# Decode-token path of the last tile: state read-out through a selection matmul, and split single-pass key-value products

A Trainium2 kernel in raw Bass, reviewed for correctness before it was run.

## The reference

~~~python
import jax, jax.numpy as jnp
from jax import lax
import numpy as np
D_MODEL = 1024
BATCH = 1
SEQ = 2048
DEPTH = 1
DEC_BATCH = 8
DEC_SEQ = 4
PAST_LEN = 16384
PAGE_SIZE = 128
W_A = D_MODEL // 2
HGRN_EXPAND = 128
H_A = W_A // HGRN_EXPAND
DK = HGRN_EXPAND
DV = W_A // H_A
CHUNK = 32
W_B = D_MODEL // 2
POOL_WINDOWS = (2, 4, 8, 16)
N_POOL_GROUPS = len(POOL_WINDOWS)
G_B = W_B // N_POOL_GROUPS
POOL_BUF = max(POOL_WINDOWS) - 1
D_IN = 4 * W_A + 2 * W_B + 2 * D_MODEL
EPS = 1e-6
kernel_name = 'hgrn2_pool_gated_hybrid_step'
def _rmsnorm(x, g):
    x32 = x.astype(jnp.float32)
    y = x32 * lax.rsqrt(jnp.mean(x32 * x32, axis=-1, keepdims=True) + EPS)
    return (y * g.astype(jnp.float32)).astype(x.dtype)
def _hgrn2_chunked(q, k, v, logf, s0):
    B, T, H, _ = q.shape
    C = CHUNK if T >= CHUNK else T
    n = -(-T // C)
    pad = n * C - T
    def to_chunks(a):
        a = jnp.pad(a, ((0, 0), (0, pad), (0, 0), (0, 0)))
        return a.reshape(B, n, C, H, a.shape[-1]).transpose(1, 0, 3, 2, 4)
    qc, kc, vc, gc = to_chunks(q), to_chunks(k), to_chunks(v), to_chunks(logf)
    causal = jnp.tril(jnp.ones((C, C), dtype=bool))
    def step(S, blk):
        qb, kb, vb, gb = blk
        b = jnp.cumsum(gb, axis=2)
        ref = b[:, :, C // 2:C // 2 + 1]
        b_last = b[:, :, C - 1:C]
        scores = jnp.einsum('bhtd,bhsd->bhts', qb * jnp.exp(b - ref), kb * jnp.exp(ref - b))
        scores = jnp.where(causal, scores, 0.0)
        o = (jnp.einsum('bhts,bhsv->bhtv', scores, vb)
             + jnp.einsum('bhtd,bhdv->bhtv', qb * jnp.exp(b), S))
        S = (jnp.exp(b_last[:, :, 0])[..., None] * S
             + jnp.einsum('bhsd,bhsv->bhdv', kb * jnp.exp(b_last - b), vb))
        return S, o
    S, o = lax.scan(step, s0, (qc, kc, vc, gc))
    o = o.transpose(1, 0, 3, 2, 4).reshape(B, n * C, H, -1)[:, :T]
    return o, S
def _multiscale_pool(u, buf, pos0):
    B, T, _ = u.shape
    u32 = u.astype(jnp.float32)
    ext = jnp.concatenate([buf.astype(jnp.float32), u32], axis=1)
    cs = jnp.concatenate([jnp.zeros((B, 1, W_B), jnp.float32), jnp.cumsum(ext, axis=1)], axis=1)
    pos = pos0 + jnp.arange(T)
    outs = []
    for gi, w in enumerate(POOL_WINDOWS):
        lo, hi = gi * G_B, (gi + 1) * G_B
        s = cs[:, POOL_BUF + 1:POOL_BUF + 1 + T, lo:hi] - cs[:, POOL_BUF + 1 - w:POOL_BUF + 1 - w + T, lo:hi]
        cnt = jnp.minimum(pos + 1, w).astype(jnp.float32)
        outs.append(s / cnt[None, :, None])
    return jnp.concatenate(outs, axis=-1) - u32
def _layer(x, s0, buf0, pos0, lb, norm_g, w_in, hgrn_norm_g, w_proj_a, w_pool, pool_scale, w_proj_b, w_out):
    B, T, _ = x.shape
    dt = x.dtype
    h = _rmsnorm(x, norm_g)
    z = h @ w_in
    q, f, i, g_a, u, g_b, m_a, m_b = jnp.split(
        z, np.cumsum([W_A, W_A, W_A, W_A, W_B, W_B, D_MODEL]).tolist(), axis=-1)
    fgate = lb + (1.0 - lb) * jax.nn.sigmoid(f.astype(jnp.float32))
    logf = jnp.log(fgate)
    kin = 1.0 - fgate
    qf = jax.nn.silu(q.astype(jnp.float32)) * (DK ** -0.5)
    hd = lambda a: a.reshape(B, T, H_A, -1)
    o, s_new = _hgrn2_chunked(hd(qf), hd(kin), hd(i.astype(jnp.float32)), hd(logf), s0)
    o = _rmsnorm(o, hgrn_norm_g) * jax.nn.silu(hd(g_a.astype(jnp.float32)))
    y_a = o.reshape(B, T, W_A).astype(dt) @ w_proj_a
    pooled = _multiscale_pool(u, buf0, pos0).reshape(B, T, N_POOL_GROUPS, G_B)
    mixed = jnp.einsum('btgc,gcd->btgd', pooled, w_pool.astype(jnp.float32)).reshape(B, T, W_B)
    yb = mixed * pool_scale.astype(jnp.float32) * jax.nn.silu(g_b.astype(jnp.float32))
    y_b = yb.astype(dt) @ w_proj_b
    merged = jax.nn.sigmoid(m_a) * y_a + jax.nn.sigmoid(m_b) * y_b
    out = x + merged @ w_out
    new_buf = jnp.concatenate([buf0.astype(dt), u], axis=1)[:, -POOL_BUF:]
    return out, s_new, new_buf
def setup_inputs(seed: int = 0) -> dict:
    key = jax.random.key(seed)
    ks = jax.random.split(key, 14)
    nrm = lambda k, s: jax.random.normal(k, s, jnp.float32)
    return {
        'x_prompt': nrm(ks[0], (BATCH, SEQ, D_MODEL)),
        'x_sample': nrm(ks[1], (DEC_BATCH, DEC_SEQ, D_MODEL)),
        'state_hgrn': 0.5 * nrm(ks[2], (DEPTH, DEC_BATCH, H_A, DK, DV)),
        'state_pool': nrm(ks[3], (DEPTH, DEC_BATCH, POOL_BUF, W_B)),
        'norm_g': 1.0 + 0.02 * nrm(ks[4], (DEPTH, D_MODEL)),
        'w_in': nrm(ks[5], (DEPTH, D_MODEL, D_IN)) * D_MODEL ** -0.5,
        'lb_logits': 0.1 * nrm(ks[6], (DEPTH + 1, W_A)),
        'hgrn_norm_g': 1.0 + 0.02 * nrm(ks[7], (DEPTH, DV)),
        'w_proj_a': nrm(ks[8], (DEPTH, W_A, D_MODEL)) * W_A ** -0.5,
        'w_pool': nrm(ks[9], (DEPTH, N_POOL_GROUPS, G_B, G_B)) * G_B ** -0.5,
        'pool_scale': 1.0 + 0.1 * nrm(ks[10], (DEPTH, W_B)),
        'w_proj_b': nrm(ks[11], (DEPTH, W_B, D_MODEL)) * W_B ** -0.5,
        'w_out': nrm(ks[12], (DEPTH, D_MODEL, D_MODEL)) * D_MODEL ** -0.5,
        'final_norm_g': 1.0 + 0.02 * nrm(ks[13], (D_MODEL,)),
    }
def reference(x_prompt, x_sample, state_hgrn, state_pool, norm_g, w_in, lb_logits, hgrn_norm_g,
              w_proj_a, w_pool, pool_scale, w_proj_b, w_out, final_norm_g):
    lbs = jnp.cumsum(jax.nn.softmax(lb_logits.astype(jnp.float32), axis=0), axis=0)
    yp, ys = x_prompt, x_sample
    hp, pp, hs, ps = [], [], [], []
    for l in range(DEPTH):
        s0p = jnp.zeros((BATCH, H_A, DK, DV), jnp.float32)
        b0p = jnp.zeros((BATCH, POOL_BUF, W_B), x_prompt.dtype)
        yp, s_p, b_p = _layer(yp, s0p, b0p, 0, lbs[l], norm_g[l], w_in[l], hgrn_norm_g[l],
                              w_proj_a[l], w_pool[l], pool_scale[l], w_proj_b[l], w_out[l])
        ys, s_s, b_s = _layer(ys, state_hgrn[l].astype(jnp.float32), state_pool[l], PAST_LEN, lbs[l],
                              norm_g[l], w_in[l], hgrn_norm_g[l], w_proj_a[l], w_pool[l],
                              pool_scale[l], w_proj_b[l], w_out[l])
        hp.append(s_p.astype(state_hgrn.dtype)); pp.append(b_p.astype(state_pool.dtype))
        hs.append(s_s.astype(state_hgrn.dtype)); ps.append(b_s.astype(state_pool.dtype))
    y_prompt = _rmsnorm(yp, final_norm_g)
    y_sample = _rmsnorm(ys, final_norm_g)
    return (y_prompt, y_sample, jnp.stack(hp), jnp.stack(pp), jnp.stack(hs), jnp.stack(ps))
_drawn_inputs = setup_inputs
def setup_inputs(seed=0):
    import zlib
    import numpy as np
    out = dict(_drawn_inputs(seed))
    spreads = {}
    factors = {}
    for name, (base, spread) in spreads.items():
        noise = np.random.default_rng([zlib.crc32(name.encode()), seed]).standard_normal(out[name].shape)
        drawn = base * np.exp(spread * noise) if base else spread * noise
        out[name] = __import__('jax').numpy.asarray(drawn.astype(out[name].dtype))
    for name, factor in factors.items():
        out[name] = (out[name] * factor).astype(out[name].dtype)
    return out
~~~

## The kernel before

This version passed the check below.

Parts that the change does not touch are left out, as marked.

~~~python
from contextlib import ExitStack
import numpy as np
import concourse.bass as bass
from concourse import mybir
F32 = mybir.dt.float32
F32R = mybir.dt.float32r
U32 = mybir.dt.uint32
ALU = mybir.AluOpType
ACT = mybir.ActivationFunctionType
P = 128
D = 1024
KD = D // P
SEQ = 2048
NB, NT = 8, 4
SAMPLE = NB * NT
T = 416
TILES = (SEQ + SAMPLE) // T
H = 4
G = 4
CHUNK = 32
NG = 3
PT = T - SAMPLE
BUF = 15
WINDOWS = (2, 4, 8, 16)
EPS = 1e-6
QSCALE = float(P) ** -0.5
RAW = 2
RING = 4
AHEAD = RING - 1
EARLY = 4
WARM = 4
FIRST = EARLY + 2
UNITS = [(kind, h) for h in range(H) for kind in "fqig"]
# ... lines 34 to 39 left out
NU = len(UNITS)
SLOT = {u: s for s, u in enumerate(UNITS)}
ACCS = []
for _kind, _i in UNITS:
    ACCS += [("ya", _i), ("yb", _i)] if _kind == "y" else [(_kind, _i)]
NA = len(ACCS)
ACC = {a: n for n, a in enumerate(ACCS)}
NZ = 4
LAST_ACC = [ACC[("yb", i)] if kind == "y" else ACC[(kind, i)] for kind, i in UNITS]
MIX_SLOT = {22: 0, 23: 1, 25: 2, 26: 3}
MEANS_SPLIT = {19 + 2 * g: g for g in range(G)}
XSQ_SLOT = {28 + 2 * k: k for k in range(KD)}
XNORM = 46
H_SLOT = {47 + k: k for k in range(KD)}
SCALED = [(kind, i) for kind, i in UNITS if kind in ("f", "q", "g", "b", "ma", "mb")]
# ... lines 55 to 61 left out
        if _s == 4 * _h + 9:
            B5_USES.append(("o", _h))
    if _s == XNORM:
        B4_USES.append(("xssq", 0))
B5_USES.append(("yssq", 0))
C_NG, C_GN, C_PS, C_FG, C_LB = 0, 8, 9, 13, 21
C_N = 29
Y_ORDER = [k for _, k in sorted([(4 * h + 13, h) for h in range(H)]
                                + [(s + 0.5, 4 + g) for s, g in MIX_SLOT.items()])]
MASKS = 26
ZEROED = 9
LN_EXP = "natural_log_exp_and_others"
LB_STEPS = 8
KJ = 4
DQ, DG, DR0, DR1, DK, C_FAC = 0, 4, 5, 8, 10, 14
POOL_OUT = 3
RC_FIRST = G + 1
YNORM = 4
def step_kernel(nc, xT, w_all, consts, w_pool, s_in, buf_in, yT, sp_out, pp_out, ss_out, ps_out):
    with ExitStack() as ctx:
        start = (int(nc.sbuf_base) + 63) // 64 * 64
        top = [start]
        def put(name, shape, dt=F32, at=None, parts=P):
            size = 4 * int(np.prod(shape))
            if at is None:
                at = top[0]
                top[0] += (size + 31) // 32 * 32
            return nc.alloc_sbuf_tensor_at(name, [parts, *shape], dt, offset=at)
        def region(size):
            at = top[0]
            top[0] += (size + 31) // 32 * 32
            return at
        B = 4 * T
        BS = (B + 255) // 256 * 256
# ... lines 96 to 104 left out
        pads = [h_at + k * BS + B for k in range(2 * KD)]
        def pad(name, shape):
            assert 4 * int(np.prod(shape)) <= BS - B
            return put(name, shape, F32, pads.pop())
# ... lines 109 to 152 left out
        sqh_at = region(B)
        sqh = put("sqh", [T], F32R, sqh_at)
        sql = {n: put(f"sql_{n}", [T], F32R, at) for n, at in (("head", hg[names.index("osq")]), ("x", xacc_at),
                                                               ("y", r3 + 6 * B))}
        xrs = xsq[0]
        xr_at = region(KD * B)
        xres = put("xres", [KD, T], F32, xr_at)
        s0 = [put(f"s0_{i}", [NB, P], F32, at) for i, at in enumerate((r3 + 4 * 4 * P, xr_at))]
        snew = [put(f"snew{i}", [NB, P], F32, at) for i, at in enumerate((r3 + 4 * B, xr_at + 4 * NB * P))]
        ktm = put("ktm", [4, P])
        vtm = put("vtm", [4, P])
        vms_at = region(2 * 4 * 4 * P)
        vms = [put(f"vms{i}", [4, P], F32, vms_at + 4 * 4 * P * i) for i in range(2)]
        xrs0 = put("xrs0", [T], F32, vms_at)
        wraw0 = [put(f"wraw0_{i}", [D], F32, xr_at + 4 * D * i) for i in range(EARLY - RAW)]
        kj_at = top[0]
        qr0 = put("qr0", [NG, 3, CHUNK])
        qr1 = put("qr1", [NG, 2, CHUNK])
        kj4 = put("kj4", [NG, 4, CHUNK])
        q4 = [put(f"q4_{i}", [NG, 4, CHUNK]) for i in range(2)]
        wph, wplo = put("wph", [G, P], F32R, kj_at), put("wplo", [G, P], F32R, kj_at + 4 * G * P)
        assert kj_at + 8 * G * P <= top[0]
# ... lines 175 to 182 left out
        EXT = BUF + T
# ... lines 184 to 188 left out
        pbs = put("pbs", [NB, BUF + NT], F32, xsq_at + exts_size + pas_size)
        assert exts_size + 2 * pas_size <= 3 * B
        wpl = put("wpl", [G, P])
        cst = pad("cst", [C_N])
        smask = put("smask", [T])
        smask_s = pad("smask_s", [SAMPLE])
        cmask = put("cmask", [NG, P])
        cmask_s = pad("cmask_s", [NB, NT])
        bmask = pad("bmask", [NB])
        ones = put("ones", [P], F32, sqh_at)
        ones_r = put("ones_r", [P], F32R)
        ident = put("ident", [P])
        lb = pad("lb", [8, H])
        eps_t = pad("eps_t", [1])
        rc = put("rc", [G, BUF])
        ptmp = pad("ptmp", [BUF])
        assert top[0] <= nc.sbuf_usable_end, (top[0], nc.sbuf_usable_end)
        lb0, oml, noml = lb[:, 0], lb[:, 1], lb[:, 2]
        Z = [ctx.enter_context(nc.psum_tensor(f"Z{i}", [P, 512], F32)) for i in range(NZ)]
        B4, B5, B6, B7 = [ctx.enter_context(nc.psum_tensor(f"B{i}", [P, 512], F32)) for i in range(4, 8)]
        def sem(name):
            return ctx.enter_context(nc.semaphore(name))
# ... lines 211 to 229 left out
        h32_made, hlo_made, y_made, vms_made = sem("h32_made"), sem("hlo_made"), sem("y_made"), sem("vms_made")
        lb_made, zeroed, ptmp_made = sem("lb_made"), sem("zeroed"), sem("ptmp_made")
        wph_made, wplo_made, pmh_made, pml_made = sem("wph_made"), sem("wplo_made"), sem("pmh_made"), sem("pml_made")
        x0_summed, gained, scaled = sem("x0_summed"), sem("gained"), sem("scaled")
        kj_made, dq_made, ktm_made, vtm_made = sem("kj_made"), sem("dq_made"), sem("ktm_made"), sem("vtm_made")
        ssplit, xsplit, ysplit = sem("ssplit"), sem("xsplit"), sem("ysplit")
        ssplit_hi, xsplit_hi, ysplit_hi = sem("ssplit_hi"), sem("xsplit_hi"), sem("ysplit_hi")
        k_made, win_made, merged = sem("k_made"), sem("win_made"), sem("merged")
        xacc_made, yacc_made, masks = sem("xacc_made"), sem("yacc_made"), sem("masks")
        y_made_pool = sem("y_made_pool")
        z_read = [sem(f"z_read{i}") for i in range(NZ)]
        b4_read, b5_read = sem("b4_read"), sem("b5_read")
        def first(t):
            return isinstance(t, int) and t == 0
        def rows(g, j):
            r = 3 - j if g == 1 else j
            return slice(r * CHUNK, (r + 1) * CHUNK)
        def nth(t, per, i):
            return t * per + (i + 1)
# ... lines 249 to 280 left out
        def _(sp):
# ... lines 282 to 294 left out
            def tile(t, last):
                for s in range(NU):
# ... lines 297 to 305 left out
                    if s == 6 and last:
                        sp.wait_ge(ysplit, t)
                        sp.dma_start(s0[0][:], s_in[0]).then_inc(s0_landed[0], 16)
                        sp.wait_ge(h32_made, (TILES - 1) * KD)
                        sp.dma_start(exts[:, :, :, 0:BUF], buf_in).then_inc(buf_landed, 16)
# ... lines 311 to 326 left out
                if last:
                    sp.dma_start(sp_out, carry[:]).then_inc(ends_stored, 16)
                    sp.wait_ge(ybm_made, nth(t, G, G - 1))
                    sp.dma_start(pp_out, ext[:, :, PT:PT + BUF]).then_inc(ends_stored, 16)
                    sp.dma_start(ps_out, exts[:, :, :, NT:NT + BUF]).then_inc(ends_stored, 16)
                    parts = [(POOL_OUT, POOL_OUT + 2), (0, 2), (POOL_OUT + 2, KD - 1), (KD - 1, KD), (2, POOL_OUT)]
                    for lo, hi in parts:
                        if hi <= POOL_OUT:
                            sp.wait_ge(y_made_pool, hi)
                        else:
                            sp.wait_ge(y_made, t * KD + hi - POOL_OUT)
                        sp.dma_start(yT[t, :, lo:hi, :], xres[:, lo:hi, :]).then_inc(y_stored, 16)
                    sp.wait_ge(ends_stored, 48)
                    sp.wait_ge(snew_stored, 16 * H)
# ... lines 341 to 349 left out
        def _(pe):
# ... lines 351 to 355 left out
            def small(t, last, s):
                for h in range(H):
# ... lines 358 to 362 left out
                    if s == base + 6:
# ... lines 364 to 366 left out
                        elif last:
                            pe.wait_ge(s_made, s_value(t, last, h - 1, NG + NB - 1))
                        else:
                            pe.wait_ge(s_made, s_value(t, last, h - 1, 3))
                        transposes(B6, vt, tv_done, vt)
                    if s == base + 7:
# ... lines 373 to 377 left out
                        else:
                            pe.wait_ge(ktm_made, nth(t, H, h - 1))
                        transposes(B7, kj4[:].rearrange("p g j n -> p (g j n)"), tk_done, e4)
                        pe.wait_ge(q_made, nth(t, 3 * H, 3 * h + 1))
# ... lines 382 to 386 left out
                            for j in range(3):
                                at = g * P + j * CHUNK
                                pe.matmul(B4[rows(g, j), at + CHUNK:(g + 1) * P], e4[:, at:at + CHUNK],
                                          after[j], start=True, stop=True)
                            for j in (3, 0, 1, 2):
                                c = slice(g * P + j * CHUNK, g * P + (j + 1) * CHUNK)
                                pe.matmul(B4[rows(g, j), c], e2[:, c], e1[:, c], start=True, stop=True)
                        pe.matmul(B4[0:SAMPLE, PT:T], e2[:, PT:T], e1[:, PT:T], start=True,
                                  stop=True).then_inc(sc_done, 1)
                    if s == base + 8:
                        pe.wait_ge(ktm_made, nth(t, H, h))
                        pe.wait_ge(vtm_made, nth(t, H, h))
                        for g in range(NG):
                            mm = pe.matmul(B6[:, g * P:(g + 1) * P], ktm[:, g, :], vtm[:, g, :], start=True, stop=True)
                        if not last:
                            mm = pe.matmul(B6[:, 3 * P:4 * P], ktm[:, 3, :], vtm[:, 3, :], start=True, stop=True)
                        mm.then_inc(p_done, 1)
                        if last:
                            pe.wait_ge(vms_made, 2 * h + 1)
                            sample_products(B7, vms[0])
                    if s == base + 9:
                        outputs(t, last, h)
# ... lines 409 to 412 left out
                if s in MIX_SLOT:
# ... lines 414 to 416 left out
                    if g == 1:
                        pe.wait_ge(ktm_made, nth(t, H, H - 1))
                    if g < 2:
                        pe.wait_ge(s_made, s_value(t, last, H - 1, NG + NB - 1 if last else 3))
                    else:
                        pe.wait_ge(ybm_made, nth(t, G, g - 2))
                    three((B6, B7)[g % 2][:, 0:T], (wph[:, g, :], wplo[:, g, :]),
                          (pooled_hi[g % 2][:], pooled_lo[g % 2][:]), True, True).then_inc(mix_done, 1)
                if s == XNORM and not last:
                    pe.wait_ge(b4_read, b4_done(t, "xssq", 0) - 1)
                    pe.wait_ge(xsplit, t + 1)
                    sum_squares(B4, "x").then_inc(xssq_done, 1)
                if s == YNORM and not first(t):
                    y_squares(t - 1, False)
            def transposes(bank, src, done, rest):
                for g in range(NG):
                    pe.transpose(bank[:, g * P:(g + 1) * P], src[:, g * P:(g + 1) * P], ident[:])
                pe.transpose(bank[0:SAMPLE, 3 * P:4 * P], rest[:, PT:T], ident[:]).then_inc(done, 1)
            def sample_products(bank, v):
                pe.matmul(bank[:], ktm[:, 3, :], v[:], start=True, stop=True).then_inc(p_done, 1)
            def y_squares(t, last):
                pe.wait_ge(ysplit, t + 1)
                pe.wait_ge(b5_read, b5_done(t, "yssq", 0) - 1)
                mm = sum_squares(B5, "y", not last)
                if last:
                    pe.wait_ge(ysq_made, nth(t, KD, KD - 1))
                    mm = pe.matmul(B5[:, 0:T], ones_r[:].bitcast(F32), ysq[(KD - 1) % 2][:], start=False, stop=True)
                mm.then_inc(yssq_done, 1)
            def sum_squares(bank, what, final=True):
                pe.matmul(bank[:, 0:T], ones_r[:], sqh[:], start=True, stop=False)
                return pe.matmul(bank[:, 0:T], ones_r[:], sql[what][:], start=False, stop=final)
            def outputs(t, last, h):
# ... lines 449 to 459 left out
                pe.wait_ge(q_made, nth(t, 3 * H, 3 * h + 2))
                for g in range(NG):
                    pe.matmul(B5[:, g * P:(g + 1) * P], s_all[:, g, :],
                              q4[h % 2][:, g].rearrange("p j n -> p (j n)"), start=False, stop=False,
                              skip_group_check=True)
                if not last:
                    mm = pe.matmul(B5[:, PT:T], s_all[:, 3, :], q2[h % 2][:, PT:T], start=False, stop=True,
                                   skip_group_check=True)
                if last:
                    pe.wait_ge(s0_landed[h % 2], 16 * (h // 2 + 1))
                    for b in range(NB):
                        c = PT + b * NT
                        mm = pe.matmul(B5[:, c:c + NT], s0[h % 2][:, b, :], q2[h % 2][:, c:c + NT],
                                       start=False, stop=(b == NB - 1), skip_group_check=True)
                mm.then_inc(o_done, 1)
            def product(t, s, acc, blocks):
                opened(t, acc)
                out = Z[ACC[acc] % NZ][:, 0:T]
                for i, (k, hi, lo, ready, value) in enumerate(blocks):
                    if ready is not None:
                        pe.wait_ge(ready, value)
                    mm = part(s, out, k, hi, lo, i == 0, i == len(blocks) - 1)
                mm.then_inc(acc_done, 1)
            def opened(t, acc):
                n = ACC[acc]
                pe.wait_ge(z_read[n % NZ], t * (NA // NZ) + n // NZ)
            def part(s, out, k, hi, lo, first, final):
                c = slice(k * P, (k + 1) * P)
                return three(out, (whi[s % RING][:, c], wlo[s % RING][:, c]), (hi[:], lo[:]), first, final)
            def tile(t, last):
                for s, (kind, i) in enumerate(UNITS):
                    if first(t) and s == 6:
                        pe.wait_ge(masks, MASKS)
                    small(t, last, s)
                    if first(t) and s < 3:
# ... lines 495 to 505 left out
                    elif kind == "out" and i < 2:
                        if i == 0:
# ... lines 508 to 515 left out
                            for u in range(2):
                                part(s + u, Z[ACC[("out", u)] % NZ][:, 0:T], KD - 1, mhi[KD - 1], mlo[KD - 1], False,
                                     True).then_inc(acc_done, 1)
                    elif kind == "out":
                        product(t, s, (kind, i), [(k, mhi[k], mlo[k], None, None) for k in range(KD)])
# ... lines 521 to 526 left out
            def first_unit():
                out = Z[0][:, 0:T]
                pe.wait_ge(whi_made, 1)
                for k in range(KD):
# ... lines 531 to 535 left out
                    if k:
                        first_low(out, k - 1, False)
                first_low(out, KD - 1, True).then_inc(acc_done, 1)
            def late_low(u):
                out = Z[u][:, 0:T]
# ... lines 541 to 568 left out
        def _(act):
            def split(t, n):
                raw_landed(act, t, n)
                act.activation(whi[n % RING][:], raw(t, n)[:], ACT.Copy).then_inc(whi_made, 1)
            def x_square(t, k):
                if k == 0:
# ... lines 575 to 577 left out
                act.activation(xacc[:] if k == 0 else xsq[k % 2][:], xin[:, k, :],
                               ACT.Square).then_inc(xsq_made, 1)
            def x_norm(value, out):
                act.wait_ge(xssq_done, value)
                act.activation(out[:], B4[:, 0:T], ACT.Ln, bias=eps_t[:], scale=1.0 / D).then_inc(b4_read, 1)
            def x_norm_exp(value, b4_value, out):
                act.wait_ge(b4_read, b4_value)
                act.activation(out[:], out[:], ACT.Exp, scale=-0.5).then_inc(xrs_made, 1)
            def h_hi(value, k):
                act.wait_ge(h32_made, (value - 2) * KD + k + 1)
                act.activation(hhi[k][:], h32[k % 2][:], ACT.Copy).then_inc(hhi_made, 1)
            def sigmoid(t, kind, i, out, done):
                if first(t):
# ... lines 591 to 610 left out
            def tile(t, last):
                for s in range(NU):
# ... lines 613 to 617 left out
                    for h in range(H):
# ... lines 619 to 622 left out
                        if s == 4 * h + 3 and not first(t):
# ... lines 624 to 627 left out
                            act.activation(v[:, 1, ::-1], zv[:, 1], ACT.Copy)
                            act.activation(vt[:, PT:T], z[:, PT:T], ACT.Copy).then_inc(z_sem("i", h), 1)
                        if s == 4 * h + 4:
                            sigmoid(t, "g", h, ga[h % 3], sg_made)
                        if s == 4 * h + 6:
                            act.wait_ge(tv_done, nth(t, H, h))
                            act.activation(vtm[:, 0:3, :], B6[:, 0:3 * P].rearrange("p (g v) -> p g v", v=P), ACT.Copy)
                            act.activation(vtm[0:SAMPLE, 3, :], B6[0:SAMPLE, 3 * P:4 * P],
                                           ACT.Copy).then_inc(vtm_made, 1)
                        if s == 4 * h + 9:
                            act.wait_ge(o_done, nth(t, H, h))
                            act.activation(osq[:], B5[:, 0:T], ACT.Square).then_inc(osq_made, 1)
                            act.activation(o_sb[:], B5[:, 0:T], ACT.Copy).then_inc(b5_read, 1)
                        if s == 4 * h + 13:
                            act.wait_ge(og_made, nth(t, H, h))
                            act.activation(yhi[h][:], og[h % 2][:], ACT.Copy).then_inc(yhi_made, 1)
                    if s % 4 == 0 and 4 <= s <= 24:
                        act.preload_act_table_set(LN_EXP)
                        if s <= 16:
# ... lines 647 to 651 left out
                    for g in range(G):
                        if s == 17 + 2 * g and not first(t):
# ... lines 654 to 656 left out
                            if last:
                                act.activation(ext[:, g, BUF:BUF + PT], z[:, 0:PT], ACT.Copy)
                                act.activation(exts[:, g, :, BUF:BUF + NT],
                                               z[:, PT:T].rearrange("p (b n) -> p b n", n=NT),
                                               ACT.Copy).then_inc(z_sem("u", g), 1)
                            else:
                                act.activation(ext[:, g, BUF:EXT], z[:, 0:T], ACT.Copy).then_inc(z_sem("u", g), 1)
                        if s == 18 + 2 * g:
                            if g == 3:
                                act.wait_ge(ylo_made, nth(t, 8, Y_ORDER.index(4)))
                            sigmoid(t, "b", g, bg[g % 3], sb_made)
                    if s == 20:
                        if first(t):
                            act.wait_ge(wpl_landed, 16)
                        act.wait_ge(sc_done, nth(t, H, H - 1))
                        act.activation(wph[:], wpl[:], ACT.Copy).then_inc(wph_made, 1)
                    if s in MEANS_SPLIT:
                        g = MEANS_SPLIT[s]
# ... lines 675 to 677 left out
                        if g >= 2:
                            act.wait_ge(mix_done, nth(t, G, g - 2))
                        act.activation(pooled_hi[g % 2][:], pooled[g % 2][:], ACT.Copy).then_inc(pmh_made, 1)
                    if s in MIX_SLOT:
                        g = MIX_SLOT[s]
                        act.wait_ge(ybm_made, nth(t, G, g))
                        act.activation(yhi[4 + g][:], bg[g % 3][:], ACT.Copy).then_inc(yhi_made, 1)
                    kind, j = UNITS[s - 1] if s else (None, 0)
                    if kind == "ma":
# ... lines 687 to 695 left out
                    if kind == "y":
                        act.wait_ge(merged, nth(t, KD, j))
                        act.activation(mhi[j][:], mA[j % 2][:], ACT.Copy).then_inc(mhi_made, 1)
                    if s in H_SLOT and not last:
                        h_hi(t + 2, H_SLOT[s])
# ... lines 701 to 706 left out
            def y_norm(t):
                act.wait_ge(yssq_done, t + 1)
                act.activation(yrs[:], B5[:, 0:T], ACT.Ln, bias=eps_t[:], scale=1.0 / D).then_inc(b5_read, 1)
                act.wait_ge(b5_read, b5_done(t, "yssq", 0))
                act.activation(yrs[:], yrs[:], ACT.Exp, scale=-0.5).then_inc(yrs_made, 1)
# ... lines 712 to 752 left out
        def _(dve):
# ... lines 754 to 770 left out
            def gated(t, kind, i, out, made, scalar):
                dve.wait_ge(made, nth(t, 4, i))
                dve.scalar_tensor_tensor(out=out[:], in0=z_bank(kind, i)[:, 0:T], scalar=scalar, in1=out[:],
                                         op0=ALU.mult, op1=ALU.mult).then_inc(z_sem(kind, i), 1)
            def sums(t, last, h):
                dve.wait_ge(logf_made, nth(t, H, h))
                parts = [(0, PT, CHUNK, smask[:, 0:PT]), (PT, T, NT, smask_s[:])] if last else [(0, T, CHUNK, smask[:])]
                for lo, hi, n, mask in parts:
                    ins = dve.tensor_tensor_scan(bc[:, lo:hi], mask, logf[:, lo:hi], 0.0, ALU.mult, ALU.add)
                ins.then_inc(b_made, 1)
                dve.wait_ge(b_made, nth(t, H, h))
                for out, at, sign in ((dd, 0, 1), (dl, 1, -1)):
                    for lo, hi, n, _ in parts:
# ... lines 784 to 788 left out
                        ins = dve.tensor_tensor(o, a, b, ALU.subtract)
                    ins.then_inc(d_made, 1)
            def queries(t, h):
                dve.wait_ge(z_sem("q", h), z_done(t, "q", h))
                dve.wait_ge(exp_made, nth(t, 4 * H, 4 * h))
                dve.tensor_tensor(q2[h % 2][:], qf[h % 2][:], e3[h % 2][:], ALU.mult).then_inc(q_made, 1)
                dve.wait_ge(exp_made, nth(t, 4 * H, 4 * h + 1))
                dve.tensor_tensor(e1[:], qf[h % 2][:], e1[:], ALU.mult).then_inc(q_made, 1)
                d = chunk_decay(h)
                for at, src in ((DQ + 1, d), (DR0 + 1, d[:, :, 1:3]), (DR1 + 1, d[:, :, 2:3]), (DK + 1, d[:, :, 3:0:-1])):
                    dve.tensor_copy(fac[:, :, at:at + src.shape[2]], src).then_inc(dq_made, 1)
                dve.wait_ge(dq_made, nth(t, 5 * H, 5 * h + 3))
                dve.tensor_tensor_scan(dec[:].rearrange("p g j -> p (g j)"), fac[:].rearrange("p g j -> p (g j)"),
# ... lines 802 to 810 left out
            def scores(t, last, h):
# ... lines 812 to 820 left out
                dve.copy_predicated(out3, mask3.bitcast(U32).rearrange("p a b -> p (a b)"),
                                    B4[0:SAMPLE, PT:T]).then_inc(b4_read, 1)
            def decayed_keys(t, h):
                dve.wait_ge(k_made, nth(t, 2 * H, 2 * h + 1))
                k2 = e4[:, 0:PT].rearrange("p (g j n) -> p g j n", g=NG, n=CHUNK)
                q = q2[h % 2][:, 0:PT].rearrange("p (g j n) -> p g j n", g=NG, n=CHUNK)
                def decayed(out, src, factors):
                    dve.tensor_tensor(out, src, factors.unsqueeze(len(src.shape) - 1).broadcast_to(list(src.shape)),
                                      ALU.mult).then_inc(kj_made, 1)
# ... lines 830 to 834 left out
            def update(t, last, h, g):
                if g == 0:
                    dve.wait_ge(p_done, p_value(t, last, h, 0))
                else:
                    dve.wait_ge(s_made, s_value(t, last, h, g - 1))
                s_in = s_all[:, g, :] if g else carry[:, h, :]
                s_out = carry[:, h, :] if g == (NG - 1 if last else NG) else s_all[:, g + 1, :]
                decay = dec[:, g, DG:DG + 1] if g < NG else e3[h % 2][:, T - 1:T]
                dve.scalar_tensor_tensor(out=s_out, in0=s_in, scalar=decay, in1=B6[:, g * P:(g + 1) * P],
                                         op0=ALU.mult, op1=ALU.add).then_inc(s_made, 1)
            def updates(t, last, h):
                for g in range(NG if last else NG + 1):
                    update(t, last, h, g)
                if last:
                    for b in range(4):
                        sample_update(t, h, b)
            def sample_update(t, h, b):
                if b % 4 == 0:
                    dve.wait_ge(p_done, p_value(t, True, h, 1 + b // 4))
                if b == 0:
                    dve.wait_ge(s0_landed[h % 2], 16 * (h // 2 + 1))
                    if h:
                        dve.wait_ge(snew_stored, 16 * h)
# ... lines 858 to 861 left out
            def means(t, last, g):
# ... lines 863 to 868 left out
                if g >= 2:
                    dve.wait_ge(mix_done, nth(t, G, g - 2))
                dve.tensor_tensor(ptmp[:], src[:, BUF:2 * BUF], rc[:, g, :], ALU.mult).then_inc(ptmp_made, 1)
                dve.scalar_tensor_tensor(out=pooled[g % 2][:, BUF:n], in0=src[:, 2 * BUF:BUF + n], scalar=1.0 / w,
                                         in1=ext[:, g, 2 * BUF:BUF + n], op0=ALU.mult, op1=ALU.subtract)
# ... lines 874 to 878 left out
                dve.tensor_tensor(pooled[g % 2][:, 0:BUF], ptmp[:], ext[:, g, BUF:2 * BUF],
                                  ALU.subtract).then_inc(pooled_made, 1)
                if not last:
                    dve.wait_ge(pooled_made, nth(t, G, g))
# ... lines 883 to 889 left out
            def merged_rest(t, j):
                dve.wait_ge(mhi_made, nth(t, KD, j))
                dve.tensor_tensor(mlo[j][:], mA[j % 2][:], mhi[j][:].bitcast(F32), ALU.subtract).then_inc(mlo_made, 1)
            def residual(t, j):
                if j == 0:
# ... lines 895 to 898 left out
            def tile(t, last):
                for s in range(NU):
# ... lines 901 to 904 left out
                        scale(*UNITS[s - 1])
                    if (s + AHEAD < NU or not last) and not (first(t) and s + AHEAD < FIRST):
                        split(t, s + AHEAD)
                    if s == 0 and not first(t):
                        residual(t - 1, KD - 1)
                    if s == 9 and first(t):
                        counts()
                    if s == 50 and first(t):
                        for v in vms:
                            dve.memset(v[:], 0.0)
                    if s == YNORM - 2 and not first(t):
                        y_split(t - 1, False)
                    if 5 <= s <= 8 and not first(t):
                        output(t - 1, range(2 * s - 10, 2 * s - 8))
                    if s % 4 == 2 and 10 <= s <= 22:
                        h = (s - 10) // 4
                        dve.wait_ge(osq_made, nth(t, H, h))
                        if h:
                            dve.wait_ge(ssq_done, nth(t, H, h - 1))
# ... lines 924 to 930 left out
                    for h in range(H):
# ... lines 932 to 942 left out
                            if h and last:
                                updates(t, last, h - 1)
                            queries(t, h)
                        if s == 4 * h + 5:
                            decayed_keys(t, h)
                        if s == 4 * h + 7:
                            scores(t, last, h)
                            dve.wait_ge(tk_done, nth(t, H, h))
                            dve.tensor_copy(ktm[:, 0:3, :], B7[:, 0:3 * P].rearrange("p (g v) -> p g v", v=P))
                            dve.tensor_copy(ktm[0:SAMPLE, 3, :], B7[0:SAMPLE, 3 * P:4 * P]).then_inc(ktm_made, 1)
                        if s == 4 * h + 6:
                            if last:
                                dve.wait_ge(vtm_made, nth(t, H, h))
                                for half in range(2):
                                    dve.tensor_tensor(
                                        vms[half][0:SAMPLE], vtm[0:SAMPLE, 3:4, :].broadcast_to([SAMPLE, 4, P]),
                                        bmask[0:SAMPLE, 4 * half:4 * half + 4].unsqueeze(2).broadcast_to([SAMPLE, 4, P]),
                                        ALU.mult).then_inc(vms_made, 1)
                        if s == 4 * h + 8 and h == H - 1:
                            updates(t, last, h)
                        if s == 4 * h + 9 and last:
                            for b in range(4, NB):
                                sample_update(t, h, b)
                        if s == 4 * h + 13:
                            dve.wait_ge(yhi_made, nth(t, 8, Y_ORDER.index(h)))
                            dve.tensor_tensor(ylo[h][:], og[h % 2][:], yhi[h][:].bitcast(F32),
                                              ALU.subtract).then_inc(ylo_made, 1)
                    if s % 4 == 0 and 12 <= s <= 24:
                        h = s // 4 - 3
# ... lines 972 to 981 left out
                    if s == 21:
                        dve.wait_ge(wph_made, t + 1)
                        dve.tensor_tensor(wplo[:], wpl[:], wph[:].bitcast(F32), ALU.subtract).then_inc(wplo_made, 1)
                    if s in MEANS_SPLIT:
                        g = MEANS_SPLIT[s]
                        dve.wait_ge(pmh_made, nth(t, G, g))
                        dve.tensor_tensor(pooled_lo[g % 2][:], pooled[g % 2][:], pooled_hi[g % 2][:].bitcast(F32),
                                          ALU.subtract).then_inc(pml_made, 1)
                    if s in MIX_SLOT:
                        g = MIX_SLOT[s]
# ... lines 992 to 996 left out
                        dve.tensor_tensor(ylo[4 + g][:], bg[g % 3][:], yhi[4 + g][:].bitcast(F32),
                                          ALU.subtract).then_inc(ylo_made, 1)
                    if kind == "y":
                        merged_rest(t, j)
# ... lines 1001 to 1010 left out
                    if s == 27 and not last:
                        for g in range(G):
                            ins = dve.memset(rc[:, g, :], 1.0 / WINDOWS[g])
                        ins.then_inc(rc_used, 1)
                if last:
                    y_split(t, True)
                    residual(t, KD - 1)
                    output(t, range(POOL_OUT, KD))
            def y_split(t, last):
# ... lines 1020 to 1024 left out
                split_squares(yacc, "y", (ysplit_hi, ysplit), t + 1)
            def split_squares(src, what, made, value):
                dve.tensor_copy(sqh[:], src[:]).then_inc(made[0], 1)
                dve.wait_ge(made[0], value)
                dve.tensor_tensor(sql[what][:], src[:], sqh[:].bitcast(F32), ALU.subtract).then_inc(made[1], 1)
            def output(t, blocks):
                dve.wait_ge(yrs_made, t + 1)
# ... lines 1032 to 1109 left out
        def _(pool):
# ... lines 1111 to 1194 left out
            for j in range(4):
                m = cmask[rows(1, j), 1, :]
                step(pool.affine_select(out=m, in_=m, compare_op=ALU.is_ge, fill=0.0, base=-j * CHUNK,
                                        pattern=[[1, P]], channel_multiplier=-1))
            m = cmask_s[:]
            step(pool.affine_select(out=m, in_=m, compare_op=ALU.is_ge, fill=0.0, base=0,
                                    pattern=[[NT, NB], [1, NT]], channel_multiplier=-1))
            step(pool.affine_select(out=m, in_=m, compare_op=ALU.is_ge, fill=0.0, base=0,
                                    pattern=[[-NT, NB], [0, NT]], channel_multiplier=1))
            step(pool.affine_select(out=bmask[:], in_=bmask[:], compare_op=ALU.is_ge, fill=0.0, base=0,
                                    pattern=[[-NT, NB]], channel_multiplier=1))
            step(pool.affine_select(out=bmask[:], in_=bmask[:], compare_op=ALU.is_ge, fill=0.0, base=NT - 1,
                                    pattern=[[NT, NB]], channel_multiplier=-1))
            step(pool.iota(rc[:], pattern=[[0, G], [1, BUF]], base=1, channel_multiplier=0,
                           allow_small_or_imprecise_dtypes=True))
            assert count[0] == MASKS
            tile(0, False)
            with pool.Fori(1, TILES - 1) as t:
                tile(t, False)
            tile(TILES - 1, True)
def column_block(w, c):
    k = w.shape[0] // P
    return w[:, c:c + P].reshape(k, P, P).transpose(1, 0, 2).reshape(P, k * P)
def kernel(x_prompt, x_sample, state_hgrn, state_pool, norm_g, w_in, lb_logits, hgrn_norm_g, w_proj_a, w_pool,
           pool_scale, w_proj_b, w_out, final_norm_g):
    import concourse.bacc as bacc
# ... lines 1221 to 1247 left out
    args = [nc.dram_tensor(n, v.shape, mybir.dt.from_np(v.dtype), kind="ExternalInput").ap()
            for n, v in arrays.items()]
    args += [nc.dram_tensor(n, v, F32, kind="ExternalOutput").ap() for n, v in outs.items()]
# ... lines 1251 to 1262 left out
~~~

## The change

In the last tile, the old states' contribution to the decode outputs now comes from eight matmuls. Each uses the decode queries as the stationary operand and writes one 32-row group of B6. Two 0/1 selection matmuls then pick the right rows and add them into B5. The key-value products for the decode states become float32r matmuls, with high and low parts stacked on partitions 0 to 95 so that one pass gives three product terms. The masks for this are built on their own semaphore, after the first tile's norm.

~~~diff
--- before.py
+++ after.py
@@ -67,9 +67,10 @@
 C_NG, C_GN, C_PS, C_FG, C_LB = 0, 8, 9, 13, 21
 C_N = 29
 Y_ORDER = [k for _, k in sorted([(4 * h + 13, h) for h in range(H)]
                                 + [(s + 0.5, 4 + g) for s, g in MIX_SLOT.items()])]
-MASKS = 26
+MASKS = 24
+SMASKS = 10
 ZEROED = 9
 LN_EXP = "natural_log_exp_and_others"
 LB_STEPS = 8
 KJ = 4
@@ -158,12 +159,17 @@
         xr_at = region(KD * B)
         xres = put("xres", [KD, T], F32, xr_at)
         s0 = [put(f"s0_{i}", [NB, P], F32, at) for i, at in enumerate((r3 + 4 * 4 * P, xr_at))]
         snew = [put(f"snew{i}", [NB, P], F32, at) for i, at in enumerate((r3 + 4 * B, xr_at + 4 * NB * P))]
-        ktm = put("ktm", [4, P])
+        ktm_at = region(4 * 4 * P)
+        ktm = put("ktm", [4, P], F32, ktm_at)
+        ks = put("ks", [P], F32R, ktm_at + 3 * 4 * P)
+        so_at = [r3 + 7 * B, xr_at + 2 * 4 * NB * P]
+        so = [put(f"so{i}", [2, P], F32, at) for i, at in enumerate(so_at)]
+        vs = [put(f"vs{i}", [P], F32R, at + 2 * 4 * P) for i, at in enumerate(so_at)]
         vtm = put("vtm", [4, P])
         vms_at = region(2 * 4 * 4 * P)
-        vms = [put(f"vms{i}", [4, P], F32, vms_at + 4 * 4 * P * i) for i in range(2)]
+        vms = [put(f"vms{i}", [4, P], F32R, vms_at + 4 * 4 * P * i) for i in range(2)]
         xrs0 = put("xrs0", [T], F32, vms_at)
         wraw0 = [put(f"wraw0_{i}", [D], F32, xr_at + 4 * D * i) for i in range(EARLY - RAW)]
         kj_at = top[0]
         qr0 = put("qr0", [NG, 3, CHUNK])
@@ -194,8 +200,9 @@
         smask_s = pad("smask_s", [SAMPLE])
         cmask = put("cmask", [NG, P])
         cmask_s = pad("cmask_s", [NB, NT])
         bmask = pad("bmask", [NB])
+        sel = [pad(f"sel{r}", [NB, NT]) for r in range(2)]
         ones = put("ones", [P], F32, sqh_at)
         ones_r = put("ones_r", [P], F32R)
         ident = put("ident", [P])
         lb = pad("lb", [8, H])
@@ -235,8 +242,10 @@
         ssplit, xsplit, ysplit = sem("ssplit"), sem("xsplit"), sem("ysplit")
         ssplit_hi, xsplit_hi, ysplit_hi = sem("ssplit_hi"), sem("xsplit_hi"), sem("ysplit_hi")
         k_made, win_made, merged = sem("k_made"), sem("win_made"), sem("merged")
         xacc_made, yacc_made, masks = sem("xacc_made"), sem("yacc_made"), sem("masks")
+        smasks, so_done, so_made, split_k, split_v = (sem("smasks"), sem("so_done"), sem("so_made"), sem("split_k"),
+                                                      sem("split_v"))
         y_made_pool = sem("y_made_pool")
         z_read = [sem(f"z_read{i}") for i in range(NZ)]
         b4_read, b5_read = sem("b4_read"), sem("b5_read")
         def first(t):
@@ -392,11 +401,15 @@
                                 c = slice(g * P + j * CHUNK, g * P + (j + 1) * CHUNK)
                                 pe.matmul(B4[rows(g, j), c], e2[:, c], e1[:, c], start=True, stop=True)
                         pe.matmul(B4[0:SAMPLE, PT:T], e2[:, PT:T], e1[:, PT:T], start=True,
                                   stop=True).then_inc(sc_done, 1)
+                        if last:
+                            sample_states(t, h)
                     if s == base + 8:
                         pe.wait_ge(ktm_made, nth(t, H, h))
                         pe.wait_ge(vtm_made, nth(t, H, h))
+                        if last:
+                            pe.wait_ge(so_made, h + 1)
                         for g in range(NG):
                             mm = pe.matmul(B6[:, g * P:(g + 1) * P], ktm[:, g, :], vtm[:, g, :], start=True, stop=True)
                         if not last:
                             mm = pe.matmul(B6[:, 3 * P:4 * P], ktm[:, 3, :], vtm[:, 3, :], start=True, stop=True)
@@ -432,9 +445,17 @@
                 for g in range(NG):
                     pe.transpose(bank[:, g * P:(g + 1) * P], src[:, g * P:(g + 1) * P], ident[:])
                 pe.transpose(bank[0:SAMPLE, 3 * P:4 * P], rest[:, PT:T], ident[:]).then_inc(done, 1)
             def sample_products(bank, v):
-                pe.matmul(bank[:], ktm[:, 3, :], v[:], start=True, stop=True).then_inc(p_done, 1)
+                pe.matmul(bank[:], ks[:], v[:], start=True, stop=True).then_inc(p_done, 1)
+            def sample_states(t, h):
+                pe.wait_ge(s0_landed[h % 2], 16 * (h // 2 + 1))
+                pe.wait_ge(vtm_made, nth(t, H, h))
+                for b in range(NB):
+                    r, j = divmod(b, 4)
+                    mm = pe.matmul(B6[j * CHUNK:(j + 1) * CHUNK, r * P:(r + 1) * P], q2[h % 2][:, PT:T],
+                                   s0[h % 2][:, b, :], start=True, stop=True)
+                mm.then_inc(so_done, 1)
             def y_squares(t, last):
                 pe.wait_ge(ysplit, t + 1)
                 pe.wait_ge(b5_read, b5_done(t, "yssq", 0) - 1)
                 mm = sum_squares(B5, "y", not last)
@@ -465,13 +486,12 @@
                 if not last:
                     mm = pe.matmul(B5[:, PT:T], s_all[:, 3, :], q2[h % 2][:, PT:T], start=False, stop=True,
                                    skip_group_check=True)
                 if last:
-                    pe.wait_ge(s0_landed[h % 2], 16 * (h // 2 + 1))
-                    for b in range(NB):
-                        c = PT + b * NT
-                        mm = pe.matmul(B5[:, c:c + NT], s0[h % 2][:, b, :], q2[h % 2][:, c:c + NT],
-                                       start=False, stop=(b == NB - 1), skip_group_check=True)
+                    pe.wait_ge(smasks, SMASKS)
+                    for r in range(2):
+                        mm = pe.matmul(B5[:, PT:T], so[h // 2][:, r, :], sel[r][:].rearrange("p b n -> p (b n)"),
+                                       start=False, stop=(r == 1), skip_group_check=True)
                 mm.then_inc(o_done, 1)
             def product(t, s, acc, blocks):
                 opened(t, acc)
                 out = Z[ACC[acc] % NZ][:, 0:T]
@@ -633,8 +653,12 @@
                             act.wait_ge(tv_done, nth(t, H, h))
                             act.activation(vtm[:, 0:3, :], B6[:, 0:3 * P].rearrange("p (g v) -> p g v", v=P), ACT.Copy)
                             act.activation(vtm[0:SAMPLE, 3, :], B6[0:SAMPLE, 3 * P:4 * P],
                                            ACT.Copy).then_inc(vtm_made, 1)
+                        if s == 4 * h + 7 and last:
+                            act.wait_ge(so_done, h + 1)
+                            act.activation(so[h // 2][:], B6[:, 0:2 * P].rearrange("p (r v) -> p r v", v=P),
+                                           ACT.Copy).then_inc(so_made, 1)
                         if s == 4 * h + 9:
                             act.wait_ge(o_done, nth(t, H, h))
                             act.activation(osq[:], B5[:, 0:T], ACT.Square).then_inc(osq_made, 1)
                             act.activation(o_sb[:], B5[:, 0:T], ACT.Copy).then_inc(b5_read, 1)
@@ -841,8 +865,15 @@
                 s_out = carry[:, h, :] if g == (NG - 1 if last else NG) else s_all[:, g + 1, :]
                 decay = dec[:, g, DG:DG + 1] if g < NG else e3[h % 2][:, T - 1:T]
                 dve.scalar_tensor_tensor(out=s_out, in0=s_in, scalar=decay, in1=B6[:, g * P:(g + 1) * P],
                                          op0=ALU.mult, op1=ALU.add).then_inc(s_made, 1)
+            def split_rows(out, src, made, value, places):
+                hi, lo = places
+                dve.tensor_copy(out[0:SAMPLE], src).then_inc(made, 1)
+                dve.tensor_copy(out[hi * SAMPLE:(hi + 1) * SAMPLE], src)
+                dve.wait_ge(made, value)
+                return dve.tensor_tensor(out[lo * SAMPLE:(lo + 1) * SAMPLE], src, out[0:SAMPLE].bitcast(F32),
+                                         ALU.subtract)
             def updates(t, last, h):
                 for g in range(NG if last else NG + 1):
                     update(t, last, h, g)
                 if last:
@@ -910,9 +941,9 @@
                     if s == 9 and first(t):
                         counts()
                     if s == 50 and first(t):
                         for v in vms:
-                            dve.memset(v[:], 0.0)
+                            dve.memset(v[:].bitcast(F32), 0.0)
                     if s == YNORM - 2 and not first(t):
                         y_split(t - 1, False)
                     if 5 <= s <= 8 and not first(t):
                         output(t - 1, range(2 * s - 10, 2 * s - 8))
@@ -948,16 +979,25 @@
                         if s == 4 * h + 7:
                             scores(t, last, h)
                             dve.wait_ge(tk_done, nth(t, H, h))
                             dve.tensor_copy(ktm[:, 0:3, :], B7[:, 0:3 * P].rearrange("p (g v) -> p g v", v=P))
-                            dve.tensor_copy(ktm[0:SAMPLE, 3, :], B7[0:SAMPLE, 3 * P:4 * P]).then_inc(ktm_made, 1)
+                            rest = B7[0:SAMPLE, 3 * P:4 * P]
+                            if last:
+                                split_rows(ks, rest, split_k, 2 * h + 1, (1, 2)).then_inc(ktm_made, 1)
+                            else:
+                                dve.tensor_copy(ktm[0:SAMPLE, 3, :], rest).then_inc(ktm_made, 1)
                         if s == 4 * h + 6:
                             if last:
                                 dve.wait_ge(vtm_made, nth(t, H, h))
+                                v = vs[h // 2]
+                                split_rows(v, vtm[0:SAMPLE, 3, :], split_v, 2 * h + 1, (2, 1)).then_inc(split_v, 1)
+                                dve.wait_ge(split_v, 2 * h + 2)
+                                dve.wait_ge(smasks, SMASKS)
+                                n = 3 * SAMPLE
                                 for half in range(2):
                                     dve.tensor_tensor(
-                                        vms[half][0:SAMPLE], vtm[0:SAMPLE, 3:4, :].broadcast_to([SAMPLE, 4, P]),
-                                        bmask[0:SAMPLE, 4 * half:4 * half + 4].unsqueeze(2).broadcast_to([SAMPLE, 4, P]),
+                                        vms[half][0:n], v[0:n].bitcast(F32).unsqueeze(1).broadcast_to([n, 4, P]),
+                                        bmask[0:n, 4 * half:4 * half + 4].unsqueeze(2).broadcast_to([n, 4, P]),
                                         ALU.mult).then_inc(vms_made, 1)
                         if s == 4 * h + 8 and h == H - 1:
                             updates(t, last, h)
                         if s == 4 * h + 9 and last:
@@ -1200,15 +1240,28 @@
             step(pool.affine_select(out=m, in_=m, compare_op=ALU.is_ge, fill=0.0, base=0,
                                     pattern=[[NT, NB], [1, NT]], channel_multiplier=-1))
             step(pool.affine_select(out=m, in_=m, compare_op=ALU.is_ge, fill=0.0, base=0,
                                     pattern=[[-NT, NB], [0, NT]], channel_multiplier=1))
-            step(pool.affine_select(out=bmask[:], in_=bmask[:], compare_op=ALU.is_ge, fill=0.0, base=0,
-                                    pattern=[[-NT, NB]], channel_multiplier=1))
-            step(pool.affine_select(out=bmask[:], in_=bmask[:], compare_op=ALU.is_ge, fill=0.0, base=NT - 1,
-                                    pattern=[[NT, NB]], channel_multiplier=-1))
             step(pool.iota(rc[:], pattern=[[0, G], [1, BUF]], base=1, channel_multiplier=0,
                            allow_small_or_imprecise_dtypes=True))
             assert count[0] == MASKS
+            count[0] = 0
+            def sample_step(ins):
+                ins.then_inc(smasks, 1)
+                count[0] += 1
+                pool.wait_ge(smasks, count[0])
+            pool.wait_ge(xrs_made, 1)
+            for j in range(3):
+                m = bmask[j * SAMPLE:(j + 1) * SAMPLE]
+                sample_step(pool.affine_select(out=m, in_=m, compare_op=ALU.is_ge, fill=0.0, base=0,
+                                               pattern=[[-NT, NB]], channel_multiplier=1))
+                sample_step(pool.affine_select(out=m, in_=m, compare_op=ALU.is_ge, fill=0.0, base=NT - 1,
+                                               pattern=[[NT, NB]], channel_multiplier=-1))
+            for r in range(2):
+                sample_step(pool.memset(sel[r][:], 0.0))
+                sample_step(pool.affine_select(out=sel[r][:], in_=sel[r][:], compare_op=ALU.not_equal, fill=1.0,
+                                               base=r * P, pattern=[[-9 * NT, NB], [-1, NT]], channel_multiplier=1))
+            assert count[0] == SMASKS
             tile(0, False)
             with pool.Fori(1, TILES - 1) as t:
                 tile(t, False)
             tile(TILES - 1, True)
~~~

## The check

The check is the build for the chip, then a run in the instruction-level simulator with its race detector on. The run must end, and the outputs must be finite and agree with the reference within bounds. The ways it can end:

A. it passes
B. a data race: two accesses to the same memory (SBUF, PSUM or DRAM) that nothing orders, a PSUM bank conflict among them
C. a semaphore race: a wait that different increments can meet, or an increment or clear that is not ordered with a wait and can change what the wait sees
D. deadlock or hang: instructions wait on each other for ever, whether the build finds the cycle, the simulator stops, or the run times out
E. NaN or inf turns up in an output or on the way
F. wrong values: finite, but they differ from the reference by more than the check allows
G. a read of memory that was never written or still holds another tile's data, or an access out of bounds
H. the build refuses the kernel: no space, an operand or instruction that the hardware rules do not allow, or a check of the builder such as low-precision accumulation
I. the chip stops the program with an error

## The review, before the run

**Counts of the new semaphores, last tile (TILES = 5, t = 4, h = 0..3)**

- `smasks`: 3 × 2 affine selects plus 2 × 2 for `sel` gives 10, equal to `SMASKS`. `masks` loses two steps, 26 to 24, and the assert agrees.
- `so_done` and `so_made`: one increment per head, waits of `h + 1`. These match.
- `split_v`: `split_rows` increments it once on the first copy, and the call site adds `.then_inc(split_v, 1)`. That is two per head. The waits `2 * h + 1` and `2 * h + 2` match.
- `split_k`: the call is `split_rows(ks, rest, split_k, 2 * h + 1, (1, 2)).then_inc(ktm_made, 1)`. Inside the helper only `dve.tensor_copy(out[0:SAMPLE], src).then_inc(made, 1)` touches `made`. The second copy carries no increment, and the final subtract increments `ktm_made`. So `split_k` rises by one per head while its wait rises by two.

For h = 0 the count is 1 and the wait is 1. For h = 1, at slot 11, the count is 2 and the wait is 3. The semaphore is new in this change, and the diff shows no other increment. The only later ones come from h = 2 and h = 3 on the same vector queue, behind this wait.

VectorE therefore stops before the low-part subtract of head 1. `ktm_made` stays at 17, while PE at `base + 8` waits for `nth(4, 4, 1)` = 18. The other engines then starve. This is the place that deserves the least trust.

**B6.** The transposes of `vt` are read by ACT into `vtm`. `sample_states` waits `vtm_made` before overwriting B6. ACT waits `so_done` before copying, and PE waits `so_made` before the chunk products. These are ordered. Each `start=True` matmul is complete in itself. The Trainium skill's PSUM page says a first matmul clears written bits, not data, so the second column block in a quadrant does not harm the first.

**B7 and `ks`.** `rest` is read up to three times before `ktm_made`, and PE writes the products into B7 only after that wait. `ks` aliases `ktm[:, 3, :]` at the right offset, 3 × 512 bytes. Rows 96 to 127 are not written here, but the earlier full-height matmul on `ktm[:, 3, :]` already needed them initialised. `vms` is zeroed there.

**`so` and `vs`.** They need 1024 + 512 = 1536 bytes, less than B = 1664. `so[0]` is rewritten for h = 1 only after PE's slot-9 read for h = 0, through `so_done`. The former contents of `r3 + 7 * B` lie in omitted lines, so a race there cannot be fully closed.

**Selection.** The fill condition gives p = 36b + n − 128r. With b = 4r + j this is 32j + 4b + n, exactly the row where `sample_states` puts token n of sequence b. For r = 0 only b = 0..3 fall in range, and for r = 1 only b = 4..7.

**Numerics.** `ks` holds hi, hi, lo and `vs` holds hi, lo, hi. The sum is hi·hi + hi·lo + lo·hi, the same three-term scheme the kernel uses elsewhere. `bmask` is rebuilt per 32-row group with the same two bases, 0 and `NT - 1`, in each group, consistent with the slice-local partition index of the `cmask` selects.

**Operand rules.** Each subtract's two inputs both start at partition 0, and only the output moves quadrant, so the two-quadrant hang described on the Trainium skill's VectorE page does not apply. Only one input is in PSUM. Each `sel` needs 128 bytes and the pad is 1792 − 1664 = 128. Whether the builder objects to `dve.memset(v[:].bitcast(F32), 0.0)` feeding a float32r matmul is not shown.

**Pool order.** `pool.wait_ge(xrs_made, 1)` comes before pool's `tile(0, False)`. It is safe if the first norm needs nothing from that tile body, which is partly omitted. If it did, the result would also be a hang.

Chances: A 2%, B 4%, C 1%, D 88%, E 1%, F 1%, G 1%, H 2%, I 0%.

Forecast: D

## The result

The version read memory that it had not written, or went out of bounds.

~~~text
RuntimeError: Attempt to read data for sbuf tensor ks_179 (id: 136) accessed memory that's potentially conflicting with
  - ktm_178 (line 90, 
~~~

## The repair

A later version passed the same check. Against the failing version:

~~~diff
--- before.py
+++ after.py
@@ -440,19 +440,19 @@
                     pe.wait_ge(xsplit, t + 1)
                     sum_squares(B4, "x").then_inc(xssq_done, 1)
                 if s == YNORM and not first(t):
                     y_squares(t - 1, False)
             def transposes(bank, src, done, rest):
                 for g in range(NG):
                     pe.transpose(bank[:, g * P:(g + 1) * P], src[:, g * P:(g + 1) * P], ident[:])
                 pe.transpose(bank[0:SAMPLE, 3 * P:4 * P], rest[:, PT:T], ident[:]).then_inc(done, 1)
             def sample_products(bank, v):
-                pe.matmul(bank[:], ks[:], v[:], start=True, stop=True).then_inc(p_done, 1)
+                pe.matmul(bank[:], ks[0:3 * SAMPLE], v[0:3 * SAMPLE], start=True, stop=True).then_inc(p_done, 1)
             def sample_states(t, h):
                 pe.wait_ge(s0_landed[h % 2], 16 * (h // 2 + 1))
                 pe.wait_ge(vtm_made, nth(t, H, h))
                 for b in range(NB):
                     r, j = divmod(b, 4)
                     mm = pe.matmul(B6[j * CHUNK:(j + 1) * CHUNK, r * P:(r + 1) * P], q2[h % 2][:, PT:T],
                                    s0[h % 2][:, b, :], start=True, stop=True)
                 mm.then_inc(so_done, 1)
             def y_squares(t, last):
@@ -976,19 +976,19 @@
                             queries(t, h)
                         if s == 4 * h + 5:
                             decayed_keys(t, h)
                         if s == 4 * h + 7:
                             scores(t, last, h)
                             dve.wait_ge(tk_done, nth(t, H, h))
                             dve.tensor_copy(ktm[:, 0:3, :], B7[:, 0:3 * P].rearrange("p (g v) -> p g v", v=P))
                             rest = B7[0:SAMPLE, 3 * P:4 * P]
                             if last:
-                                split_rows(ks, rest, split_k, 2 * h + 1, (1, 2)).then_inc(ktm_made, 1)
+                                split_rows(ks, rest, split_k, h + 1, (1, 2)).then_inc(ktm_made, 1)
                             else:
                                 dve.tensor_copy(ktm[0:SAMPLE, 3, :], rest).then_inc(ktm_made, 1)
                         if s == 4 * h + 6:
                             if last:
                                 dve.wait_ge(vtm_made, nth(t, H, h))
                                 v = vs[h // 2]
                                 split_rows(v, vtm[0:SAMPLE, 3, :], split_v, 2 * h + 1, (2, 1)).then_inc(split_v, 1)
                                 dve.wait_ge(split_v, 2 * h + 2)
                                 dve.wait_ge(smasks, SMASKS)
~~~

## Which parts matter

Each of these was run through the same check:

- only the part of the repair at lines 449 to 449 (from `pe.matmul(bank[:], ks[:], v[:], start=True, stop=True).then_inc(p_done`) of the failing version: deadlocked ("DeadlockException: Deadlock detected! / simulate(): machine quiescent with 25 timeline(s) still parked — deadlock: /   core 0 I-10666: parked on SemWait { wait: SyncWait { sync_type: semaphore, id: 133, ant_name: Some("exp_made"), wait_mode: sem_ge_imm, wait_value: Some(75), wait_reg: None }, receive_overhead_ns: 35 }")
- only the part of the repair at lines 985 to 985 (from `split_rows(ks, rest, split_k, 2 * h + 1, (1, 2)).then_inc(ktm_made, 1)`) of the failing version: read memory that it had not written, or went out of bounds, as before

## Why

**First fault: the height of the `ks` read.** The change puts `ks = put("ks", [P], F32R, ktm_at + 3 * 4 * P)` on the bytes of `ktm[:, 3, :]`. In the last tile `split_rows` fills `ks` with three groups of `SAMPLE` = 32 rows: `out[0:SAMPLE]`, then groups 1 and 2 from `places`. That is partitions 0 to 95.

`sample_products` then reads all of it: `pe.matmul(bank[:], ks[:], v[:], ...)`. Partitions 96 to 127 were never written through `ks`. Whatever they hold was stored through `ktm`. The simulator refuses this matmul's read of bytes that still belong to another tensor, and the message names this pair: `ks_179` read, `ktm_178` in conflict. The old kernel made the same full-height read as `ktm[:, 3, :]`, under the tensor's own name, so nothing objected.

**Second fault: the count of `split_k`.** The call is `split_rows(ks, rest, split_k, 2 * h + 1, (1, 2)).then_inc(ktm_made, 1)`. Only the first copy in the helper increments `split_k`, so it rises by one per head while the wait rises by two. The waits are 1, 3, 5, 7.

- Head 0: count 1, wait 1, passes.
- Head 1: count 2, wait 3, blocked. The next increment is head 2's first copy, which stands behind this wait on the same VectorE queue.

**Why the read shows first.** There are five tiles, so in the last one (t = 4) head 0 brings `ktm_made` to `nth(4, 4, 0)` = 17. PE's `base + 8` step for head 0 waits for that, then reaches `sample_products(B7, vms[0])`. In code order this comes before anything that needs head 1's `ktm_made` of 18, which the blocked wait withholds. So head 0's read runs, and raises the error, although the kernel also contains a deadlock. The message as printed does not say which of head 0's products raised it; `vms[0]` is the first in the code shown.

**The repair.** The part runs separate the two faults.

- Line 449 alone, `ks[0:3 * SAMPLE], v[0:3 * SAMPLE]`, removes the read error; the run then deadlocks. Both operands shrink because they share the 96 contraction rows.
- Line 985 alone, `h + 1` for `2 * h + 1`, leaves the read error as before.
- Both together pass, so both are needed, and each cures one fault.

Line 449 drops no product. `vms` is cleared over its full height by `dve.memset(v[:].bitcast(F32), 0.0)`, and the new products write only `vms[half][0:n]` with `n = 3 * SAMPLE`. Rows 96 to 127 of the moving operand are therefore zero.

The printed deadlock line, `exp_made` waiting for 75, belongs to one of 25 parked timelines. With 16 counts per tile, 75 = 4 × 16 + 11, the third count of head 2. That is consistent with an engine left ahead of VectorE, which is stuck in head 1, but it is a consequence and not the cause. Which engine it is lies in lines left out.

## On a chip

The read of rows 96 to 127 would probably leave the values right on a chip: those rows meet zeros in `vms`, and the old kernel passed with the same full-height read, so they held finite data; this rests on the code and that earlier pass, and no chip run is shown. The `split_k` wait would hang the chip, since the Trainium skill's page on debugging hangs lists unsatisfiable semaphore waits as a cause of hangs.

## The review in hindsight

The review looked at the right rows and let them go: "Rows 96 to 127 are not written here, but the earlier full-height matmul on `ktm[:, 3, :]` already needed them initialised." That treats initialisation as a property of the bytes. The `put` line for `ks` shows a second tensor laid over `ktm`. The read in `sample_products` is through `ks`, whose only writes cover three groups of 32 rows. In the simulator, bytes stored through `ktm` do not count as written for `ks`. The review had already seen that rows 96 to 127 are not written through `ks`; this rule was the step it missed. G received 1%.

The `split_k` count was correct: one increment per head against `2 * h + 1`, blocked at head 1 with count 2 and wait 3. The run with only line 449 repaired deadlocks, and adding line 985 lets it pass, so D was a real fault. It was not the first. The review's own figures put the stall in head 1, after `ktm_made` reached 17. Head 0's product is released at 17, so the doubtful read comes earlier. Having found the hang, the review did not ask what executes before it.

## What to carry to other kernels

When a new tensor is laid over part of an old one, compare the rows written through the new name with the rows read through it. Data stored under the old name does not count for the checker, even where zeros in the other operand cancel it. When one helper with a semaphore argument is called from two places, count the increments at each call site separately. After finding a deadlock, trace what runs before it, because an earlier fault is reported first.
